# A change to a kernel

A Trainium2 kernel in Tile. Each change is traced through the code before it is run; then its result is given, and at the end why.

## The inputs

From the reference program:

~~~python
D_MODEL = 1024
BATCH = 1
SEQ = 256
DEPTH = 1
SB_HEADS = 8
SB_HEAD_DIM = 64
SB_WIDTH = SB_HEADS * SB_HEAD_DIM
DIFF_HEADS = 4
DIFF_HEAD_DIM = 64
DIFF_V_DIM = 2 * DIFF_HEAD_DIM
DIFF_QK_WIDTH = DIFF_HEADS * 2 * DIFF_HEAD_DIM
DIFF_V_WIDTH = DIFF_HEADS * DIFF_V_DIM
N_BRANCHES = 2
IN_WIDTH = 3 * SB_WIDTH + 2 * DIFF_QK_WIDTH + DIFF_V_WIDTH + N_BRANCHES * D_MODEL
Q_BLOCK = 128
N_EXPERTS = 32
TOP_K = 4
D_EXPERT = D_MODEL
SWIGLU_LIMIT = 7.0
SWIGLU_ALPHA = 1.702
RMS_EPS = 1e-6
N_MOD = 6
kernel_name = 'hybrid_sb_diffattn_moe_block'
_drawn_inputs = setup_inputs
def setup_inputs(seed: int = 0) -> dict:
    key = jax.random.key(seed)
    ks = jax.random.split(key, 24)
    D = D_MODEL
    L = DEPTH
    def nrm(k, shape, std):
        return jax.random.normal(k, shape, jnp.float32) * std
    return {
        'x': nrm(ks[0], (BATCH, SEQ, D), 1.0),
        'c': nrm(ks[1], (BATCH, D), 1.0),
        'w_mod': nrm(ks[2], (L, D, N_MOD * D), 0.5 * D ** -0.5),
        'b_mod': nrm(ks[3], (L, N_MOD * D), 0.01),
        'g_pre_mix': 1.0 + nrm(ks[4], (L, D), 0.05),
        'g_post_mix': 1.0 + nrm(ks[5], (L, D), 0.05),
        'w_in': nrm(ks[6], (L, D, IN_WIDTH), D ** -0.5),
        'lambda_q1': nrm(ks[7], (L, DIFF_HEAD_DIM), 0.1),
        'lambda_k1': nrm(ks[8], (L, DIFF_HEAD_DIM), 0.1),
        'lambda_q2': nrm(ks[9], (L, DIFF_HEAD_DIM), 0.1),
        'lambda_k2': nrm(ks[10], (L, DIFF_HEAD_DIM), 0.1),
        'g_subln': 1.0 + nrm(ks[11], (L, DIFF_V_DIM), 0.05),
        'w_branch_sb': nrm(ks[12], (L, SB_WIDTH, D), SB_WIDTH ** -0.5),
        'w_branch_diff': nrm(ks[13], (L, DIFF_V_WIDTH, D), DIFF_V_WIDTH ** -0.5),
        'w_out': nrm(ks[14], (L, D, D), D ** -0.5),
        'g_pre_ffn': 1.0 + nrm(ks[15], (L, D), 0.05),
        'g_post_ffn': 1.0 + nrm(ks[16], (L, D), 0.05),
        'w_router': nrm(ks[17], (L, D, N_EXPERTS), D ** -0.5),
        'b_router': nrm(ks[18], (L, N_EXPERTS), 0.01),
        'w_gate_up': nrm(ks[19], (L, N_EXPERTS, D, 2 * D_EXPERT), D ** -0.5),
        'b_gate_up': nrm(ks[20], (L, N_EXPERTS, 2 * D_EXPERT), 0.01),
        'w_down': nrm(ks[21], (L, N_EXPERTS, D_EXPERT, D), D_EXPERT ** -0.5),
        'b_down': nrm(ks[22], (L, N_EXPERTS, D), 0.01),
    }
def setup_inputs(seed=0):
    import zlib
    import numpy as np
    out = dict(_drawn_inputs(seed))
    spreads = {}
    factors = {'lambda_k1': 200.0,
     'lambda_q2': 8.0,
     'lambda_k2': 8.0,
     'g_post_ffn': 4.062,
     'b_router': 2.814,
     'b_gate_up': 8.0,
     'b_down': 8.0,
     'lambda_q1': 64.0}
    for name, (base, spread) in spreads.items():
        noise = np.random.default_rng([zlib.crc32(name.encode()), seed]).standard_normal(out[name].shape)
        drawn = base * np.exp(spread * noise) if base else spread * noise
        out[name] = __import__('jax').numpy.asarray(drawn.astype(out[name].dtype))
    for name, factor in factors.items():
        out[name] = (out[name] * factor).astype(out[name].dtype)
    return out
~~~

## The kernel

This version passes the check below. Parts that the changes do not touch are left out, as marked.

~~~python
from contextlib import ExitStack
import concourse.bass as bass
import concourse.tile as tile
from concourse import mybir
from concourse._compat import with_exitstack
FT = mybir.dt.float32
FR = mybir.dt.float32r
I32 = mybir.dt.int32
U32 = mybir.dt.uint32
AF = mybir.ActivationFunctionType
OP = mybir.AluOpType
AX = mybir.AxisListType
PSUM = bass.MemoryType.PSUM
D = 1024
S = 256
NK = D // 128
E = 32
TOPK = 4
EPS = 1e-6
LAM_INIT = 0.2
N_SPLIT = 2
EXP_LN = "natural_log_exp_and_others"
N_LATE = 6
CHUNKS = ((64, 32), (96, 32), (128, 64), (192, 64))
class Slots:
    def __init__(self, nc):
        self.nc = nc
        self.items = []
        self.queue = {}
        self.gone = set()
        self.pools = {}
        self.tiles = {}
        self.issued = 0
    def occupant(self, name, slot):
        self.queue.setdefault(slot, []).append(name)
    def add(self, src, shape, slot, pieces=1):
        self.items.append((src, shape, slot, pieces))
        self.occupant(len(self.items) - 1, slot)
        return len(self.items) - 1
    def ready(self, name, slot):
        q = self.queue[slot]
        at = q.index(name)
        return slot in self.pools and all(o in self.gone for o in q[:at])
    def pump(self):
        while self.issued < len(self.items):
# ... lines 46 to 48 left out
            t = self.pools[slot].tile([128] + list(shape), FT, name=f"w{slot}", tag=f"w{slot}")
# ... lines 50 to 56 left out
    def again(self, i, slot):
        src, shape, _, _ = self.items[i]
        self.tiles[i] = self.pools[slot].tile([128] + list(shape), FT, name=f"w{slot}", tag=f"w{slot}")
        self.nc.sync.dma_start(self.tiles[i], src)
    def data(self, name, slot, shape, dt=FT):
        assert self.ready(name, slot), name
        return self.pools[slot].tile(shape, dt, name=name, tag=f"w{slot}")
    def done(self, *names):
        self.gone.update(names)
        self.pump()
    def get(self, i):
        return self.tiles[i]
@with_exitstack
def hybrid_layer(ctx: ExitStack, tc: tile.TileContext, x, c, w_mod, b_mod, g_pre_mix, g_post_mix,
                 w_in, lambda_q1, lambda_k1, lambda_q2, lambda_k2, g_subln, w_branch_sb,
                 w_branch_diff, w_out, g_pre_ffn, g_post_ffn, w_router, b_router, w_gate_up,
                 b_gate_up, w_down, b_down, out):
    nc = tc.nc
    mm = nc.tensor.matmul
    W = Slots(nc)
    def rows_of(src, q, n):
        return src[q * n * 128:(q + 1) * n * 128].rearrange("(k p) f -> p k f", p=128)
    def mod_item(g, q, slot):
        c0, width = MODS[g]
        n = 4096 // width
        i_mod.setdefault(g, []).append(W.add(rows_of(w_mod[0, :, c0:c0 + width], q, n), (n, width), slot,
                                             2 if g in "ac" and q == 1 else 1))
    MODS = {"c": (1024, 1024), "a": (0, 1024), "g": (2048, 1024), "h": (3072, 1024), "s": (4096, 1024), "f": (5120, 1024)}
    i_mod, i_win = {}, []
# ... lines 86 to 90 left out
    for g in range(11):
        if g in mods_at:
            mod_item(*mods_at[g], 1 if g % 2 or g > 9 else 3)
        if g < 10:
            i_win.append(W.add(w_in[0, :, g * 512:(g + 1) * 512].rearrange("(k p) f -> p k f", p=128), (8, 512),
                               win_slot[g], 4 if g < 2 else 1))
        if g == 0:
            for q in range(2):
                mod_item("a", q, 2 + q)
    for name, slot in (("sb", 4), ("df", 5), ("gt", 6), ("yT", 7)):
        W.occupant(name, slot)
    i_br = [W.add([w[0, :, c0:c0 + 512].rearrange("(k p) f -> p k f", p=128) for w in (w_branch_sb, w_branch_diff)],
                  (8, 512), slot) for c0, slot in ((0, 4), (512, 2))]
    i_out = [W.add(rows_of(w_out[0], q, 4), (4, D), slot) for q, slot in ((0, 0), (1, 5))]
    i_moe = len(W.items)
    order = [3, 1, 4, 2, 6, 7, 0, 5, 8, 9]
    def moe_slot():
        return order[(len(W.items) - i_moe) % len(order)]
    i_gu, i_dn = {}, {}
    def gu_items(j):
        i_gu[j] = [W.add(rows_of(w_gate_up[0, j], q, 2), (2, 2048), moe_slot()) for q in range(4)]
    def dn_items(j):
        i_dn[j] = [W.add(rows_of(w_down[0, j], q, 4), (4, D), moe_slot(), (2, 4)[q] if j == E - 1 else 1)
                   for q in range(2)]
    for j in range(E):
        if 0 < j < E - 1:
            gu_items(j)
            dn_items(j - 1)
        elif j == 0:
            gu_items(j)
        else:
            dn_items(j - 1)
            gu_items(j)
            dn_items(j)
    early = ctx.enter_context(tc.tile_pool(name="early", bufs=1))
    for slot in range(8):
        W.pools[slot] = early
    keep = ctx.enter_context(tc.tile_pool(name="keep", bufs=1))
    small = ctx.enter_context(tc.tile_pool(name="small", bufs=2))
    nc.scalar.preload_act_table_set(EXP_LN)
    rows = keep.tile([89, 128], FT, name="rows")
    xt = keep.tile([128, 2, D], FT, name="xt")
    r0 = 0
    cuts = {}
    for name, src in (("c", c), ("b_mod", b_mod), ("g_pre_mix", g_pre_mix), ("g_post_mix", g_post_mix),
                      ("g_pre_ffn", g_pre_ffn), ("g_post_ffn", g_post_ffn), ("g_subln", g_subln)):
        n = src.shape[1] // 128
        nc.sync.dma_start(rows[r0:r0 + n, :], src.rearrange("o (r p) -> (o r) p", p=128))
        if name == "c":
            nc.sync.dma_start(xt, x[0].rearrange("(t p) d -> p t d", p=128))
        cuts[name] = r0
        r0 += n
    W.pump()
    ident = keep.tile([128, 128], FT, name="ident")
# ... lines 145 to 147 left out
    ones = keep.tile([128, 128], FT, name="ones")
    nc.vector.memset(ones, 1.0)
    eps = keep.tile([128, 1], FT, name="eps")
    nc.vector.memset(eps, EPS)
    iota = keep.tile([128, S], FT, name="iota")
    nc.gpsimd.iota(iota, pattern=[[1, S]], base=1, channel_multiplier=0, allow_small_or_imprecise_dtypes=True)
    cols = keep.tile([128, 89], FT, name="cols")
    modc = keep.tile([128, 48], FT, name="modc")
    af = keep.tile([128, NK], FT, name="af")
    bcol = keep.tile([128, E * 16], FT, name="bcol")
    br = keep.tile([128, E], FT, name="br")
    nc.gpsimd.dma_start(br, bass.AP(tensor=b_router.tensor, offset=b_router.offset, ap=[[0, 128], [1, E]]))
    ggf = keep.tile([128, NK], FT, name="ggf")
    comb = keep.tile([128, 2, E], FT, name="comb")
    rank = keep.tile([128, 2, E], FT, name="rank")
    cnt = keep.tile([1, 2, E + 1], I32, name="cnt")
    rs = keep.tile([128, 2], FT, name="rs")
    m8 = keep.tile([128, 2, 8], FT, name="m8")
    oh = keep.tile([128, 2, TOPK, E], FT, name="oh")
    msk = keep.tile([128, 2, E], FT, name="msk")
    def col(name, n=NK):
        return cols[:, cuts[name]:cuts[name] + n]
    state_act = {}
    def rstd_of(ssum, n, name, w=1):
        r = small.tile([128, w], FT, name=name + "_r")
        nc.scalar.activation(r, ssum, AF.Ln, bias=eps, scale=1.0 / n)
        state_act["exp"] = nc.scalar.activation(r, r, AF.Exp, scale=-0.5)
        return r
    class Mod:
        def __init__(self, g, psp, sbp, mtag, ptag, stag):
            self.g, self.psp, self.sbp, self.ptag, self.stag = g, psp, sbp, ptag, stag
            self.c0, self.width = MODS[g]
            self.w = self.width // 4
            self.ps = psp.tile([128, self.w], FT, name="ps_mod", tag=mtag)
        def step(self, q):
            n = 4096 // self.width
            wt = W.get(i_mod[self.g][q])
            for kk in range(n):
                k = q * n + kk
                for s in range(4):
                    mm(self.ps[32 * s:32 * s + 32, :], cact[:, k, :], wt[:, kk, self.w * s:self.w * (s + 1)],
                       start=(k == 0), stop=(k == NK - 1), skip_group_check=True)
            W.done(i_mod[self.g][q])
        def spread(self, k):
            wt = W.get(i_mod[self.g][k // 4])[:, k % 4, :]
            if k == 0:
                self.acc = self.sbp.tile([128, self.width], FT, name="mod_acc", tag="macc", bufs=1)
                nc.vector.tensor_scalar(self.acc, wt, sg[:, k:k + 1], None, op0=OP.mult)
            else:
                nc.vector.scalar_tensor_tensor(self.acc, wt, sg[:, k:k + 1], self.acc, op0=OP.mult, op1=OP.add)
            if k % 4 == 3:
                W.done(i_mod[self.g][k // 4])
        def gather_spread(self):
            for s in range(4):
                mm(self.ps[32 * s:32 * s + 32, :], ones[:, :32], self.acc[:, self.w * s:self.w * (s + 1)],
                   start=True, stop=True, skip_group_check=True)
            self.finish()
        def finish(self):
            rw = self.sbp.tile([128, self.w], FT, name="mod_rows", tag=self.stag)
            nc.vector.tensor_copy(rw, self.ps)
            nj = self.w // 128
            pt = self.psp.tile([128, nj, 128], FT, name="ps_modt", tag=self.ptag)
# ... lines 210 to 217 left out
    def mod(m):
        return modc[:, 8 * m:8 * m + 8]
    def bcast_row(dst, colt, psp, ptag):
        for h in range(2):
            pb = psp.tile([128, 4, 128], FT, name="ps_bc", tag=ptag)
            for j in range(4):
                k = 4 * h + j
                nc.tensor.transpose(pb[:, j, :], colt[:, k:k + 1].to_broadcast([128, 128]), ident)
            nc.vector.tensor_copy(dst[h], pb.rearrange("p a b -> p (a b)"))
    left = ExitStack()
    mq = left.enter_context(tc.tile_pool(name="mixl", bufs=1))
    def close_left():
        left.close()
        W.pools[8] = W.pools[9] = ctx.enter_context(tc.tile_pool(name="late", bufs=1))
        W.pump()
    with tc.tile_pool(name="mix", bufs=1, side="right") as mp, \
            tc.tile_pool(name="work", bufs=3, side="right") as wk, \
            tc.tile_pool(name="psp", bufs=3, space=PSUM) as psp, tc.tile_pool(name="psa", bufs=4, space=PSUM) as psa, \
            tc.tile_pool(name="psm", bufs=1, space=PSUM) as psm:
        def proj_ps(shape, name):
            return psp.tile(shape, FT, name=name, tag="p")
        def att_ps(shape, name):
            return psa.tile(shape, FT, name=name, tag="a")
        def wk3(shape, name, dt=FT):
            return wk.tile(shape, dt, name=name, tag="tc", bufs=3)
        cact = mp.tile([128, NK, 32], FT, name="cact")
        wra = mp.tile([128, NK, E], FT, name="wra")
        cst = mp.tile([128, E], FT, name="cst")
        sumi = mp.tile([128, E], FT, name="sumi")
        nc.vector.tensor_reduce(sumi, ident.rearrange("p (s e) -> p e s", e=E), AX.X, OP.add)
        wr = mp.tile([128, NK, E], FT, name="wr")
        nc.gpsimd.dma_start(wr, w_router[0].rearrange("(k p) e -> p k e", p=128))
        nuinc = mp.tile([128, 128], FT, name="nuinc")
# ... lines 251 to 253 left out
        ustr = mp.tile([128, 128], FT, name="ustr")
        nc.gpsimd.tensor_tensor(ustr, ones, nuinc, op=OP.add)
        nones = mp.tile([128, 128], FT, name="nones")
        nc.vector.memset(nones, -1.0)
        dist = mp.tile([128, 384], FT, name="dist")
# ... lines 259 to 265 left out
        lv = mp.tile([128, 4, 64], FT, name="lv")
# ... lines 267 to 269 left out
        for t in range(2):
            ss = small.tile([128, 1], FT, name="ss")
# ... lines 272 to 275 left out
        for k2 in range(4):
# ... lines 277 to 281 left out
            pys.append(py)
        W.done("y1")
        pc = psm.tile([128, 128], FT, name="ps_c", tag="m")
        nc.tensor.transpose(pc[:, :89], rows, ident[:89, :89])
        nc.vector.tensor_copy(cols, pc[:, :89])
        sg = mp.tile([128, NK], FT, name="sg")
# ... lines 288 to 292 left out
        def all_steps(g):
            m = Mod(g, psm, wk, "m", "m", "tc")
            for q in range(2):
                m.step(q)
            m.finish()
        am = mp.tile([128, NK], FT, name="am")
        hT = mq.tile([128, 2, NK, S], FR, name="hT", tag="hT")
        def make_h(bias):
            for k in range(NK):
                hx = wk3([128, S], "hx")
                if bias:
                    nc.scalar.activation(hx, pys[k // 2][:, k % 2, :], AF.Identity, bias=mod(0)[:, k:k + 1],
                                         scale=am[:, k:k + 1])
                else:
                    nc.scalar.activation(hx, pys[k // 2][:, k % 2, :], AF.Copy, scale=am[:, k:k + 1])
                nc.vector.tensor_copy(hT[:, 0, k, :], hx)
                state_act["h"] = nc.vector.tensor_tensor(hT[:, 1, k, :], hx, hT[:, 0, k, :].bitcast(FT),
                                                         op=OP.subtract)
        all_steps("c")
        nc.vector.scalar_tensor_tensor(am, mod(1), 1.0, col("g_pre_mix"), op0=OP.add, op1=OP.mult)
        make_h(False)
        def shift_share(w):
            sh = wk3([128, NK, 32], "sh")
            nc.vector.tensor_copy(sh, mod(0)[:, :, None].to_broadcast([128, NK, 32]))
            pb = psm.tile([128, 128], FT, name="ps_sh", tag="m")
# ... lines 318 to 323 left out
            pt = psm.tile([128, 128], FT, name="ps_sht", tag="m")
            nc.tensor.transpose(pt, rw, ident)
            share = mp.tile([128, 4], FT, name="share")
            nc.vector.tensor_copy(share, pt[:, 0:128:32])
            return share
        def split(w):
            hi = mq.tile(list(w.shape), FR, name="whi", tag="wh", bufs=N_SPLIT)
            lo = mq.tile(list(w.shape), FR, name="wlo", tag="wl", bufs=N_SPLIT)
            nc.scalar.copy(hi, w)
            nc.vector.tensor_tensor(lo, w, hi.bitcast(FT), op=OP.subtract)
            return hi, lo
        def passes(w_pair, x_pair):
            return ((w_pair[0], x_pair[0]), (w_pair[0], x_pair[1]), (w_pair[1], x_pair[0]))
# ... lines 337 to 341 left out
        def split_ahead(n):
            while state["next"] < len(quarters) and len(ready) < n:
                kind, g, q = quarters[state["next"]]
                item = {"win": i_win, "br": i_br, "out": i_out}[kind][g]
# ... lines 346 to 350 left out
                elif kind == "br":
                    w = wt[:, 4 * q[0]:4 * q[0] + 4, 256 * q[1]:256 * q[1] + 256]
                else:
                    w = wt[:, q // 2 * 2:q // 2 * 2 + 2, 512 * (q % 2):512 * (q % 2) + 512]
                ready.append(split(w))
                state["next"] += 1
                if q in (3, (1, 1)) and item != i_win[0]:
                    W.done(item)
        def next_quarter():
            split_ahead(N_SPLIT)
            return ready.pop(0)
        banks = {}
        def unit_T(g, q, evac, stack=None):
            if q == 0:
                banks[g] = [proj_ps([128, 2, S], "ps_p") for _ in range(2)]
            wp = next_quarter()
            if g == 0 and q == 3:
                stack.enter_context(tc.issue_after(state_act["mod"].ins))
            for f in range(4):
                ps = banks[g][f // 2]
                for kk in range(2):
                    k = 2 * q + kk
                    for i, (w, a) in enumerate(passes(wp, (0, 1))):
                        mm(ps[:, f % 2, :], w[:, kk, f * 128:(f + 1) * 128], hT[:, a, k, :],
                           start=(k == 0 and i == 0 and f % 2 == 0), stop=(k == NK - 1 and i == 2),
                           skip_group_check=True)
                if q == 3 and f % 2 and evac:
                    evac(f - 1, ps)
        def unit_V(g, q, dst):
# ... lines 380 to 382 left out
            for t in range(2):
                ps = banks[g][t]
                for kk in range(2):
                    k = 2 * q + kk
                    for i, (w, a) in enumerate(passes(wp, (0, 1))):
                        mm(ps, hT[:, a, k, t * 128:(t + 1) * 128], w[:, kk, :],
                           start=(k == 0 and i == 0), stop=(k == NK - 1 and i == 2), skip_group_check=True)
                if q == 3:
                    nc.vector.tensor_copy(dst[:, t, :], ps)
        def to(dst, scale=None):
            def evac(f0, ps):
                if f0:
                    nc.vector.tensor_scalar(dst[:, f0:f0 + 2, :], ps, scale or 1.0, None, op0=OP.mult)
                else:
                    nc.scalar.activation(dst[:, f0:f0 + 2, :], ps, AF.Copy, scale=scale or 1.0)
            return evac
        data = {}
        def unit(u):
            g, q = divmod(u, 4)
            if g == 0 and q == 0:
                sb = W.data("sb", 4, [128, 3, 4, S])
                data["sb"] = (sb[:, 0], sb[:, 1], sb[:, 2].rearrange("p (t a) s -> p t (a s)", t=2))
            if g == 3 and q == 0:
                df = W.data("df", 5, [128, 3, 4, S])
                data["df"] = (df[:, 0], df[:, 1], df[:, 2].rearrange("p (t a) s -> p t (a s)", t=2))
                yT = W.data("yT", 7, [128, 2, 2, 4, S], FR)
                data["ys"] = (yT[:, 0, 0], yT[:, 0, 1])
                data["yd"] = (yT[:, 1, 0], yT[:, 1, 1])
            if g == 6 and q == 0:
                data["gt"] = W.data("gt", 6, [128, 16, S])
            if g < 6:
                d = data["sb" if g < 3 else "df"][g % 3]
                if u < 4:
                    with ExitStack() as stack:
                        unit_T(g, q, None, stack)
                    if u == 2:
                        all_steps("a")
                    if u == 3:
                        share = shift_share(W.get(i_win[0]))
                        W.done(i_win[0])
                        make_h(True)
                        for f in range(4):
# ... lines 425 to 433 left out
        def diagonal(t):
            dg = t.rearrange("p (a b) -> p a b", b=128)[:, 0:3:2, :]
            nc.gpsimd.affine_select(out=dg, in_=dg, pattern=[[0, 2], [1, 128]], compare_op=OP.is_gt, fill=0.0,
                                    base=0, channel_multiplier=-1)
        def sb_z(hp):
            qs, ks, _ = data["sb"]
            pzs = [att_ps([128, 384], "ps_z") for _ in range(2)]
            for b in range(2):
                for s in range(2):
                    q = qs[64 * s:64 * s + 64, hp, 128 * b:]
                    kk = ks[64 * s:64 * s + 64, hp, 128 * b:128 * b + 128]
                    mm(pzs[s][:, 256 * b:256 + 128 * b], kk, q, start=(b == 0), stop=False, skip_group_check=True)
            rms = []
            for s in range(2):
                ab = wk.tile([128, 384], FT, name="ab", tag="ta", bufs=4)
# ... lines 449 to 451 left out
                rm = wk.tile([128, 384], FT, name="rm", tag="tb", bufs=2)
                nc.vector.scalar_tensor_tensor(rm, pzs[s], 0.0, ab, op0=OP.max, op1=OP.add)
                diagonal(rm)
                rms.append(rm)
            sbt[hp] = (pzs, rms)
        def sb_c(hp):
            pzs, rms = sbt[hp]
            aTs = []
            for pz, rm in zip(pzs, rms):
                mm(pz, nuinc, rm, start=False, stop=False, skip_group_check=True)
                mm(pz[:, 128:256], nones, rm[:, 256:384], start=False, stop=True, skip_group_check=True)
                aT = wk3([128, 384], "aT")
                nc.scalar.activation(aT, pz, AF.Exp)
                diagonal(aT)
                aTs.append(aT)
            sbt[hp] = aTs
        def sb_o(hp):
# ... lines 469 to 479 left out
            if hp == 3:
                W.done("sb")
        lp = mp.tile([128, 2, 64], FT, name="lp")
        ls = mp.tile([128, 2], FT, name="ls")
        lam = mp.tile([128, 1], FT, name="lam")
        gsub = mp.tile([128, 1], FT, name="gsub")
        def find_lambda():
            with tc.issue_after(state_act["h"].ins):
                nc.vector.tensor_tensor(lp, lv[:, 0:4:2, :], lv[:, 1:4:2, :], op=OP.mult)
            nc.vector.tensor_reduce(ls, lp, AX.X, OP.add)
            nc.scalar.activation(ls, ls, AF.Exp)
            nc.vector.tensor_tensor(lam, ls[:, 0:1], ls[:, 1:2], op=OP.subtract)
            nc.vector.tensor_scalar(lam, lam, LAM_INIT, None, op0=OP.add)
            nc.vector.tensor_scalar(gsub, col("g_subln", 1), 1.0 - LAM_INIT, None, op0=OP.mult)
        dft = {}
        cut = (slice(0, 128), slice(128, 384))
        def df_z(h):
            qd, kd, _ = data["df"]
            slope = 2.0 ** (-2.0 * (h + 1))
            mx = small.tile([128, 2, 2], FT, name="mx")
            sm = small.tile([128, 2, 2], FT, name="sm")
# ... lines 501 to 506 left out
            for s in range(2):
                z = wk.tile([128, 384], FT, name="z", tag="ta", bufs=4)
                nc.vector.scalar_tensor_tensor(z, dist, slope, pzs[s], op0=OP.mult, op1=OP.add)
                for qb in range(2):
                    nc.vector.tensor_reduce(mx[:, s, qb:qb + 1], z[:, cut[qb]], AX.X, OP.max, negate=True)
                for qb in range(2):
                    nc.scalar.activation(z[:, cut[qb]], z[:, cut[qb]], AF.Exp, bias=mx[:, s, qb:qb + 1],
# ... lines 514 to 522 left out
        def df_o(h):
# ... lines 524 to 528 left out
            wT = wk.tile([128, 384], FT, name="wT", tag="tb", bufs=2)
# ... lines 530 to 532 left out
            mm(po[:, 0, :], wT[:, 0:128], v0, start=True, stop=True, skip_group_check=True)
            mm(po[:, 1, :], wT[:, 128:256], v0, start=True, stop=False, skip_group_check=True)
            mm(po[:, 1, :], wT[:, 256:384], v1, start=False, stop=True, skip_group_check=True)
            od = wk3([128, 2, 128], "od")
            sd = small.tile([128, 2], FT, name="sd")
# ... lines 538 to 543 left out
            if h == 3:
                W.done("df")
        def df_t(h):
            od = dft[h]
            yd = data["yd"]
            pt = att_ps([128, S], "ps_ot")
            for qb in range(2):
                nc.tensor.transpose(pt[:, qb * 128:(qb + 1) * 128], od[:, qb, :], ident)
            nc.vector.tensor_scalar(yd[0][:, h, :], pt, gsub, None, op0=OP.mult)
            nc.vector.scalar_tensor_tensor(yd[1][:, h, :], pt, gsub, yd[0][:, h, :].bitcast(FT), op0=OP.mult,
                                           op1=OP.subtract)
        mods = {}
        def mod_step(g, k):
            if k == 0:
                mods[g] = Mod(g, psm, wk, "m", "m", "tc")
            mods[g].spread(k)
        def mod_part(g, q):
            if q == 0:
                mods[g] = Mod(g, psm, wk, "m", "m", "tc")
            mods[g].step(q)
            if q == 1:
                mods[g].finish()
        def mod_end(g):
            mods[g].gather_spread()
        def preload_exp_ln():
            nc.scalar.preload_act_table_set(EXP_LN)
        after = {}
        for u, f, *a in ((10, find_lambda), (11, sb_z, 0), (12, sb_z, 1), (13, sb_c, 0), (14, sb_o, 0), (15, sb_c, 1), (16, sb_z, 2),
                         (16, sb_o, 1), (18, sb_c, 2), (18, sb_z, 3), (19, sb_o, 2), (20, sb_c, 3), (22, sb_o, 3),
                         (23, df_z, 0), (25, df_z, 1), (26, df_o, 0), (28, df_t, 0), (28, df_o, 1), (29, df_z, 2),
                         (31, df_t, 1), (31, df_z, 3), (32, df_o, 2), (34, df_o, 3), (35, df_t, 2), (37, df_t, 3)):
            after.setdefault(u, []).append((f, a))
        for i in range(16):
            after.setdefault(7 + i, []).append((mod_step, ("gh"[i // 8], i % 8)))
            if i % 8 == 7:
                after.setdefault(9 + i, []).append((mod_end, ("gh"[i // 8],)))
        for i in range(4):
            after.setdefault((25, 29, 33, 39)[i], []).append((mod_part, ("sf"[i // 2], i % 2)))
        for u in range(40):
            unit(u)
            for f, a in after.get(u, []):
                f(*a)
        gt, ys, yd = data["gt"], data["ys"], data["yd"]
        with tc.issue_after(state_act["exp"].ins):
            for h in range(4):
                last = nc.scalar.activation(gt[:, 4 * h:4 * h + 4, :], gt[:, 4 * h:4 * h + 4, :], AF.Sigmoid)
        with tc.issue_after(last.ins):
            preload_exp_ln()
        gtm = [wk.tile([128, 512], FT, name="gtm", tag="ta", bufs=4) for _ in range(2)]
        ggm = mp.tile([128, NK], FT, name="ggm")
# ... lines 594 to 609 left out
        mg = mq.tile([128, 2, NK, S], FR, name="mg", tag="hT")
        for i2 in range(4):
            i0 = 2 * i2
            for b, y in enumerate((ys, yd)):
                wp = next_quarter()
                ps = proj_ps([128, 2, S], "ps_b")
                for a in range(2):
                    for k in range(4):
                        for i, (w, v) in enumerate(passes(wp, y)):
                            mm(ps[:, a, :], w[:, k, a * 128:(a + 1) * 128], v[:, k, :],
                               start=(k == 0 and i == 0), stop=(k == 3 and i == 2))
                g = gt[:, 8 * b + i0:8 * b + i0 + 2, :]
                nc.vector.tensor_tensor(g, ps, g, op=OP.mult)
# ... lines 623 to 625 left out
            nc.vector.tensor_tensor(mg[:, 1, i0:i0 + 2, :], g0, mg[:, 0, i0:i0 + 2, :].bitcast(FT), op=OP.subtract)
        W.done("gt", "yT")
        nc.vector.tensor_tensor(ggf, mod(5), col("g_post_ffn"), op=OP.mult)
        pso, pqs, xTs, tms, sss = {}, {}, {}, {}, {}
        pr = psm.tile([128, 2, E], FT, name="ps_r", tag="m")
        def out_unit(k2, h):
            if k2 == 0:
                for t in range(2):
                    pso[t, h] = att_ps([128, 512], "ps_out")
            wp = next_quarter()
            for t in range(2):
                for kk in range(2):
                    k = 2 * k2 + kk
                    for i, (w, a) in enumerate(passes(wp, (0, 1))):
                        mm(pso[t, h], mg[:, a, k, t * 128:(t + 1) * 128], w[:, kk, :],
                           start=(k == 0 and i == 0), stop=(k == NK - 1 and i == 2), skip_group_check=True)
        ss1 = small.tile([128, 2, 2], FT, name="ss1")
        ss2 = small.tile([128, 2, 2], FT, name="ss2")
        def out_half(t, h):
            if h == 0 and t:
                both = wk.tile([128, 2, 512], FT, name="tm2", tag="macc", bufs=1)
                tms[t, 0], tms[t, 1] = both[:, 0, :], both[:, 1, :]
            elif not t:
                tms[t, h] = wk.tile([128, 512], FT, name="tm", tag="ta", bufs=4)
            sq = wk3([128, 512], "sq")
            nc.scalar.activation(sq, pso[t, h], AF.Square, accum_out=ss1[:, h, t:t + 1])
            nc.vector.tensor_tensor(tms[t, h], pso[t, h], gtm[h], op=OP.mult)
        def total_rstd(ss, dst):
            st = small.tile([128, 2], FT, name="st")
            nc.vector.tensor_tensor(st, ss[:, 0, :], ss[:, 1, :], op=OP.add)
            nc.scalar.activation(dst, st, AF.Ln, bias=eps, scale=1.0 / D)
            nc.scalar.activation(dst, dst, AF.Exp, scale=-0.5)
        ro = small.tile([128, 2], FT, name="ro")
        def new_x(t, h):
            hs = slice(h * 512, (h + 1) * 512)
            nc.vector.scalar_tensor_tensor(xt[:, t, hs], tms[t, h], ro[:, t:t + 1], xt[:, t, hs], op0=OP.mult,
                                           op1=OP.add)
            nc.scalar.activation(pso[t, h], xt[:, t, hs], AF.Square, accum_out=ss2[:, h, t:t + 1])
        def route_T(t, h):
            px = proj_ps([128, 4, 128], "ps_x1")
            for j in range(4):
                k = 4 * h + j
                nc.tensor.transpose(px[:, j, :], xt[:, t, k * 128:(k + 1) * 128], ident)
            xTs[t, h] = wk3([128, 4, 128], "xT")
            if h:
                nc.scalar.copy(xTs[t, h], px)
            else:
                nc.vector.tensor_copy(xTs[t, h], px)
        def route_mm(t, h):
            if h == 0:
                pqs[t] = att_ps([128, 128], "ps_q")
            for s in range(4):
                mm(pqs[t][32 * s:32 * s + 32, :], wra[:, 4 * h + s, :], xTs[t, h][:, s, :], start=(h == 0),
                   stop=(h == 1), skip_group_check=True)
        def route_top(t):
# ... lines 681 to 684 left out
            lg = small.tile([128, E], FT, name="lg")
            nc.vector.scalar_tensor_tensor(lg, pl, rs[:, t:t + 1], cst, op0=OP.mult, op1=OP.add)
            ix = small.tile([128, 8], U32, name="ix")
            nc.vector.max(m8[:, t, :], lg)
            nc.vector.max_index(ix, m8[:, t, :], lg)
            ixf = small.tile([128, TOPK], FT, name="ixf")
# ... lines 691 to 694 left out
        def route_rank(t):
            mm(pr[:, t, :], ustr, msk[:, t, :], start=(t == 0), stop=True)
            if t == 0:
                mm(pr[:, 1, :], ones, msk[:, 0, :], start=True, stop=False)
            nc.vector.scalar_tensor_tensor(rank[:, t, :], pr[:, t, :], 1.0, msk[:, t, :], op0=OP.add, op1=OP.mult)
        for k2 in range(4):
# ... lines 701 to 721 left out
    mk = ctx.enter_context(tc.tile_pool(name="moe", bufs=1, side="right"))
    wk = ctx.enter_context(tc.tile_pool(name="ework", bufs=1, side="right"))
    dram = ctx.enter_context(tc.tile_pool(name="dram", bufs=1, space=bass.MemoryType.DRAM))
    aov = mk.tile([128, 256], FT, name="aov")
    aov_far = dram.tile([128, 1280], FT, name="aov_far")
    rp = mk
    bd = wk.tile([2 * E, 512], FT, name="bd", tag="guo")
    for h in range(2):
        nc.gpsimd.dma_start(bd[h * E:(h + 1) * E, :], b_down[0, :, h * 512:(h + 1) * 512])
    psy = ctx.enter_context(tc.tile_pool(name="psy", bufs=1, space=PSUM))
    pst = ctx.enter_context(tc.tile_pool(name="pst", bufs=2, space=PSUM))
    yps = [[psy.tile([128, 512], FT, name=f"y{t}{h}") for h in range(2)] for t in range(2)]
    def counts_and_weights():
        pn = pst.tile([1, E], FT, name="ps_n", tag="t")
        for t in range(2):
            mm(pn, ones[:, 0:1], msk[:, t, :], start=(t == 0), stop=(t == 1))
        cf = rp.tile([1, E + 2], FT, name="cf")
        nc.vector.memset(cf, 0.0)
        nc.vector.tensor_copy(cf[:, 1:E + 1], pn)
        nc.vector.tensor_copy(cnt[:, 0, :], cf[:, 1:E + 2])
        nc.vector.tensor_reduce(cf[:, E + 1:E + 2], cf[:, 1:1 + N_LATE], AX.X, OP.max)
        nc.vector.memset(cf[:, 1:1 + N_LATE], 0.0)
        nc.vector.tensor_tensor(cnt[:, 1, :], cf[:, 0:E + 1], cf[:, 1:E + 2], op=OP.max)
        pw = rp.tile([128, 2, TOPK], FT, name="pw")
        ng = rp.tile([128, 2], FT, name="ng")
        nc.vector.tensor_scalar(ng, m8[:, :, 0], -1.0, None, op0=OP.mult)
        sm4 = rp.tile([128, 2], FT, name="sm4")
        for t in range(2):
            nc.scalar.activation(pw[:, t, :], m8[:, t, :TOPK], AF.Exp, bias=ng[:, t:t + 1], accum_out=sm4[:, t:t + 1])
        nc.vector.reciprocal(sm4, sm4)
        nc.vector.tensor_tensor(pw, pw, sm4[:, :, None].to_broadcast([128, 2, TOPK]), op=OP.mult)
        for t in range(2):
            nc.vector.tensor_tensor(oh[:, t], oh[:, t], pw[:, t, :, None].to_broadcast([128, TOPK, E]), op=OP.mult)
            nc.vector.tensor_reduce(comb[:, t, :], oh[:, t].rearrange("p j e -> p e j"), AX.X, OP.add)
    psg = ctx.enter_context(tc.tile_pool(name="psg", bufs=1, space=PSUM))
    def modulated(dst, src, k):
        if k % 2:
            nc.scalar.activation(dst, src, AF.Identity, bias=bf[:, k:k + 1], scale=af[:, k:k + 1])
        else:
            nc.vector.tensor_scalar(dst, src, af[:, k:k + 1], bf[:, k:k + 1], op0=OP.mult, op1=OP.add)
    def gather(experts, s0, C, tag):
        n = len(experts)
        p = wk.tile([128, 2, n, C], FT, name="p", tag="p")
# ... lines 765 to 768 left out
        xe = wk.tile([128, NK, n, C], FT, name="xe", tag=tag)
        w = 2 if n * C > 128 else 4
        for k0 in range(0, NK, w):
            px = pst.tile([128, w, n * C], FT, name="ps_x", tag="t")
            for j in range(w):
                for t in range(2):
                    mm(px[:, j, :], xt[:, t, (k0 + j) * 128:(k0 + j + 1) * 128],
                       p[:, t].rearrange("p a b -> p (a b)"), start=(t == 0), stop=(t == 1))
            for j in range(w):
                k = k0 + j
                modulated(xe[:, k].rearrange("p a b -> p (a b)"), px[:, j, :], k)
        return xe
    def scatter_rows(e, s0, tag, bufs, C=64):
        n = 128 // C
        pw = wk.tile([128, 2, n, C], FT, name="pwt", tag="pwt")
        for t in range(2):
            nc.vector.tensor_scalar(pw[:, t], iota[:, None, s0:s0 + C].to_broadcast([128, n, C]),
                                    rank[:, t, e:e + 1], comb[:, t, e:e + 1], op0=OP.is_equal, op1=OP.mult)
        pp = pst.tile([128, S], FT, name="ps_s", tag="t")
        for t in range(2):
            nc.tensor.transpose(pp[:, t * 128:(t + 1) * 128], pw[:, t].rearrange("p a b -> p (a b)"), ident)
        st = wk.tile([128, S], FT, name="st_e", tag=tag, bufs=bufs)
        nc.scalar.copy(st, pp)
        return st
    def up_mm(e, C, xe, release=False):
        n = 128 // C
        nb = 4 // n
        pg = psg.tile([128, nb, 512], FT, name="ps_g", tag="g")
        for k in range(NK):
            wt = W.get(i_gu[e][k // 2])
            for b in range(nb):
                for s in range(n):
                    c0 = s * nb * 512 + b * 512
                    mm(pg[s * C:(s + 1) * C, b, :], xe[:, k, :], wt[:, k % 2, c0:c0 + 512],
                       start=(k == 0), stop=(k == NK - 1), skip_group_check=True)
            if release and k % 2:
                W.done(i_gu[e][k // 2])
        return pg
    def up_out(pg, b, tag, bufs):
        gu = wk.tile([128, 512], FT, name="gu", tag=tag, bufs=bufs)
        if b % 2:
            nc.vector.tensor_copy(gu, pg[:, b, :])
        else:
            nc.scalar.copy(gu, pg[:, b, :])
        return gu
    def up_act(e, C, b, gu, act):
        pt = pst.tile([128, 4, 128], FT, name="ps_t", tag="t")
        for j in range(4):
            nc.tensor.transpose(pt[:, j, :], gu[:, j * 128:(j + 1) * 128], ident)
        gate = wk.tile([128, 4, 64], FT, name="gate", tag="gate")
        up = wk.tile([128, 4, 64], FT, name="up", tag="up")
        sig = act[:, 4 * b:4 * b + 4, :]
        for m, dst in enumerate((gate, up)):
            b0 = e * 16 + 8 * m
            if C == 64:
                nc.vector.tensor_tensor(dst, pt[:, :, 64 * m:64 * m + 64],
                                        bcol[:, b0 + 4 * b:b0 + 4 * b + 4, None].to_broadcast([128, 4, 64]),
                                        op=OP.add)
            else:
                bias = bcol[:, b0:b0 + 8].rearrange("p (s j) -> p j s", j=4)
                nc.vector.tensor_tensor(dst.rearrange("p j (s c) -> p j s c", c=C),
# ... lines 830 to 832 left out
        nc.scalar.activation(sig, gate, AF.Sigmoid, scale=1.702)
        nc.vector.tensor_scalar(up, up, 7.0, -7.0, op0=OP.min, op1=OP.max)
        nc.vector.scalar_tensor_tensor(up, up, 1.0, gate, op0=OP.add, op1=OP.mult)
        nc.vector.tensor_tensor(sig, sig, up, op=OP.mult)
    def down_32(e, act, tag):
        pd = pst.tile([128, 512], FT, name="ps_d", tag="t")
        for k in range(NK):
            wt = W.get(i_dn[e][k // 4])
            a = act[:, k % 4, (k // 4) * 32:(k // 4) * 32 + 32]
            for h in range(2):
                c0 = 64 * h + 32 * (k % 2)
                mm(pd[c0:c0 + 32, :], a, wt[:, k % 4, h * 512:(h + 1) * 512], start=(k < 2), stop=(k >= NK - 2),
                   skip_group_check=True)
        dn = wk.tile([128, 512], FT, name="dn", tag=tag)
        nc.vector.tensor_copy(dn, pd)
        return dn
    def down(e, C, act, tag, release=False):
        nj = C // 8
        pd = pst.tile([128, 512], FT, name="ps_d", tag="t")
        for k in range(NK):
            wt = W.get(i_dn[e][k // 4])
            a = act[:, k % nj, (k // nj) * C:(k // nj) * C + C]
            for h in range(2):
                mm(pd[64 * h:64 * h + C, :], a, wt[:, k % 4, h * 512:(h + 1) * 512],
                   start=(k == 0), stop=(k == NK - 1), skip_group_check=True)
            if release and k % 4 == 3:
                W.done(i_dn[e][k // 4])
        dn = wk.tile([128, 512], FT, name="dn", tag=tag)
        if e < E - 1:
            nc.vector.tensor_copy(dn, pd)
        else:
            state_act["down"] = nc.scalar.copy(dn, pd)
        return dn
    def more_scatter(e, i, a):
        s0, C = CHUNKS[i]
        st = scatter_rows(e, s0, "so", 1, C)
        scatter(down(e, C, a, "guo") if C == 64 else down_32(e, a, "guo"), st)
    def scatter(dn, st, first=False):
        for t in range(2):
            for h in range(2):
                mm(yps[t][h], st[64 * h:64 * h + 64, t * 128:(t + 1) * 128], dn[64 * h:64 * h + 64, :],
                   start=first, stop=False, skip_group_check=True)
    def scatter_bias():
        c2 = wk.tile([128, 2, 2, E], FT, name="c2", tag="pwt")
        nc.vector.tensor_copy(c2, comb[:, :, None, :].to_broadcast([128, 2, 2, E]))
        pct = pst.tile([2 * E, S], FT, name="ps_ct", tag="t")
        for t in range(2):
            nc.tensor.transpose(pct[:, t * 128:(t + 1) * 128], c2[:, t].rearrange("p a e -> p (a e)"), ident)
        ct = wk.tile([2 * E, S], FT, name="ct", tag="so")
        nc.vector.tensor_copy(ct, pct)
        for t in range(2):
            for h in range(2):
                mm(yps[t][h], ct[h * E:(h + 1) * E, t * 128:(t + 1) * 128], bd[h * E:(h + 1) * E, :], start=False,
                   stop=False, skip_group_check=True)
    def chunk_act(i, write):
        s0, C = CHUNKS[i]
        if i == 0:
            return aov.rearrange("p (j m) -> p j m", m=64), None
        a = wk.tile([128, C // 8, 64], FT, name="ao", tag="xo")
        far = aov_far[:, (s0 - 96) * 8:(s0 - 96 + C) * 8].rearrange("p (j m) -> p j m", m=64)
        if not write:
            nc.scalar.dma_start(a, far)
        return a, far
    def more_down(e, i, count):
        s0, C = CHUNKS[i]
        with tc.If(count > s0):
            more_scatter(e, i, chunk_act(i, False)[0])
            if i + 1 < len(CHUNKS):
                more_down(e, i + 1, count)
    def more_up(e, i, count):
        s0, C = CHUNKS[i]
        with tc.If(count > s0):
            xo = gather([e], s0, C, "xo")[:, :, 0, :] if i else pairs[e // 2][:, :, e % 2, 64:96]
            pg = up_mm(e, C, xo)
            a, far = chunk_act(i, True)
            for b in range(C // 32):
                up_act(e, C, b, up_out(pg, b, "guo", 1), a)
            if far is not None:
                nc.scalar.dma_start(far, a)
            if i + 1 < len(CHUNKS):
                more_up(e, i + 1, count)
    def all_more(e, i, count):
        s0, C = CHUNKS[i]
        with tc.If(count > s0):
            if i == 0:
                for q in range(4):
                    W.again(i_gu[e][q], redo_slots[q])
                for q in range(2):
                    W.again(i_dn[e][q], redo_slots[4 + q])
            pg = up_mm(e, C, gather([e], s0, C, "xo")[:, :, 0, :])
            a = wk.tile([128, C // 8, 64], FT, name="ao", tag="xo")
            for b in range(C // 32):
                up_act(e, C, b, up_out(pg, b, "guo", 1), a)
            more_scatter(e, i, a)
            if i + 1 < len(CHUNKS):
                all_more(e, i + 1, count)
    def load_count(i, j):
        return nc.values_load(cnt[0:1, i, j:j + 1], min_val=0, max_val=S)
    redo_slots = [W.items[k][2] for k in i_gu[E - 1] + i_dn[E - 2]]
    free_slot = next(i for i in order if i not in redo_slots + [W.items[k][2] for k in i_dn[E - 1]])
    pairs, gus, acts, sts, dns = {}, {}, {}, {}, {}
    def gather_pair(j):
        pairs[j // 2] = gather([j, j + 1], 0, 64 if j < N_LATE else 96, "xe")
    def activate(j):
        acts[j] = wk.tile([128, 8, 64], FT, name="act", tag="act", bufs=2)
        for b in range(2):
            up_act(j, 64, b, gus[j][b], acts[j])
    for j in range(E):
        if j >= 2:
            scatter(dns[j - 2], sts[j - 2], j == 2)
        if j == 3:
            scatter_bias()
        if j % 2 == 0:
            gather_pair(j)
        if j:
            activate(j - 1)
        if j == E - 1:
            for e in (j - 1, j):
                sts[e] = scatter_rows(e, 0, "st_e", 2)
            gtf = W.pools[free_slot].tile([128, 2, 512], FT, name="gtf", tag=f"w{free_slot}")
            gtf = [gtf[:, h, :] for h in range(2)]
            bcast_row(gtf, ggf, pst, "t")
            dns[j - 1] = down(j - 1, 64, acts[j - 1], "dn")
        pg = up_mm(j, 64, pairs[j // 2][:, :, j % 2, 0:64], j < N_LATE)
        gus[j] = [up_out(pg, b, "gu", 2) for b in range(2)]
        if j == 0:
            counts_and_weights()
        elif j < E - 1:
            sts[j - 1] = scatter_rows(j - 1, 0, "st_e", 2)
            dns[j - 1] = down(j - 1, 64, acts[j - 1], "dn", j <= N_LATE)
        else:
            scatter(dns[j - 1], sts[j - 1])
            activate(j)
        if j >= N_LATE:
            with tc.If(load_count(1, j) > 64):
                if j > N_LATE:
                    more_down(j - 1, 0, load_count(0, j - 1))
                more_up(j, 0, load_count(0, j))
        W.done(*(i_gu[j] if j >= N_LATE else []), *(i_dn[j - 1] if j > N_LATE else []))
    with tc.If(load_count(1, E) > 64):
        more_down(E - 1, 0, load_count(0, E - 1))
        for e in range(N_LATE):
            all_more(e, 0, load_count(0, e))
    dns[E - 1] = down(E - 1, 64, acts[E - 1], "dn")
    with tc.issue_after(state_act["down"].ins):
        nc.scalar.preload_act_table_set(EXP_LN)
    scatter(dns[E - 1], sts[E - 1])
    for t in range(2):
        ss = small.tile([128, 2], FT, name="sso")
        tmp, sq = (W.pools[i].tile([128, 2, 512], FT, name="fin", tag=f"w{i}") for i in redo_slots[2 * t:2 * t + 2])
        for h in range(2):
            nc.scalar.activation(sq[:, h, :], yps[t][h], AF.Square, accum_out=ss[:, h:h + 1])
            nc.vector.tensor_tensor(tmp[:, h, :], yps[t][h], gtf[h], op=OP.mult)
        sa = small.tile([128, 1], FT, name="sa")
        nc.vector.tensor_tensor(sa, ss[:, 0:1], ss[:, 1:2], op=OP.add)
        r = rstd_of(sa, D, "rz")
        for h in range(2):
            hs = slice(h * 512, (h + 1) * 512)
            nc.vector.scalar_tensor_tensor(tmp[:, h, :], tmp[:, h, :], r, xt[:, t, hs], op0=OP.mult, op1=OP.add)
            eng = nc.sync if h else nc.scalar
            eng.dma_start(out[0, t * 128:(t + 1) * 128, hs], tmp[:, h, :])
_INS = ['x', 'c', 'w_mod', 'b_mod', 'g_pre_mix', 'g_post_mix', 'w_in', 'lambda_q1', 'lambda_k1', 'lambda_q2',
        'lambda_k2', 'g_subln', 'w_branch_sb', 'w_branch_diff', 'w_out', 'g_pre_ffn', 'g_post_ffn', 'w_router',
        'b_router', 'w_gate_up', 'b_gate_up', 'w_down', 'b_down']
_OUTS = [((1, S, D), 'float32')]
def kernel(**inputs):
# ... lines 999 to 1002 left out
    from concourse.bass_utils import run_bass_kernel_spmd as _run
    nc = _bacc.Bacc("TRN2", target_bir_lowering=False, num_devices=1)
    arrays, args = {}, []
    for name in _INS:
        a = _np.ascontiguousarray(inputs[name])
        arrays[f"in_{name}_dram"] = a
        args.append(nc.dram_tensor(f"in_{name}_dram", a.shape, _mybir.dt.from_np(a.dtype), kind="ExternalInput").ap())
    for i, (shape, dtype) in enumerate(_OUTS):
        dt = _mybir.dt.from_np(_np.dtype(dtype))
        args.append(nc.dram_tensor(f"out_{i}_dram", shape, dt, kind="ExternalOutput").ap())
    with _tile.TileContext(nc) as tc:
        hybrid_layer(tc, *args)
    r = _run(nc, [arrays], core_ids=[0])
# ... lines 1016 to 1018 left out
~~~

## The check

Each version is built for the chip and then run in the instruction-level simulator with its race detector on. The run must end, and the outputs must be finite and agree with the reference within bounds. A version can fail by a data race, a semaphore race, a deadlock, NaN or inf, wrong values, a read of memory that it has not written, or a refusal by the build. The simulator fills memory that was never written with NaN and refuses most reads of bytes that still belong to an earlier tile. Tile gives a tile its slot at its first write; tiles of one tag take their slots in the order in which the code first writes them, while other ready work may be reordered; a deadlock over slots is found when the kernel is built.

## Change 1, to the kernel above

~~~diff
--- before.py
+++ after.py
@@ -107,8 +107,9 @@
     def moe_slot():
         return order[(len(W.items) - i_moe) % len(order)]
     i_gu, i_dn = {}, {}
-    def gu_items(j):
-        i_gu[j] = [W.add(rows_of(w_gate_up[0, j], q, 2), (2, 2048), moe_slot()) for q in range(4)]
+    def gu_items(j, qs=range(4)):
+        i_gu.setdefault(j, []).extend(W.add(rows_of(w_gate_up[0, j], q, 2), (2, 2048), moe_slot(),
+                                            2 if j == E - 1 and q == 3 else 1) for q in qs)
     def dn_items(j):
         i_dn[j] = [W.add(rows_of(w_down[0, j], q, 4), (4, D), moe_slot(), (2, 4)[q] if j == E - 1 else 1)
                    for q in range(2)]
@@ -119,8 +120,9 @@
         elif j == 0:
             gu_items(j)
         else:
+            gu_items(j, range(2))
             dn_items(j - 1)
-            gu_items(j)
+            gu_items(j, range(2, 4))
             dn_items(j)
     early = ctx.enter_context(tc.tile_pool(name="early", bufs=1))
     for slot in range(8):
@@ -740,6 +742,7 @@
         nc.vector.tensor_copy(cf[:, 1:E + 1], pn)
         nc.vector.tensor_copy(cnt[:, 0, :], cf[:, 1:E + 2])
         nc.vector.tensor_reduce(cf[:, E + 1:E + 2], cf[:, 1:1 + N_LATE], AX.X, OP.max)
+        nc.vector.tensor_tensor(cf[:, E + 1:E + 2], cf[:, E + 1:E + 2], cf[:, E - 1:E], op=OP.max)
         nc.vector.memset(cf[:, 1:1 + N_LATE], 0.0)
         nc.vector.tensor_tensor(cnt[:, 1, :], cf[:, 0:E + 1], cf[:, 1:E + 2], op=OP.max)
         pw = rp.tile([128, 2, TOPK], FT, name="pw")
@@ -790,11 +793,12 @@
         st = wk.tile([128, S], FT, name="st_e", tag=tag, bufs=bufs)
         nc.scalar.copy(st, pp)
         return st
-    def up_mm(e, C, xe, release=False):
+    def up_mm(e, C, xe, release=False, pg=None, ks=range(NK)):
         n = 128 // C
         nb = 4 // n
-        pg = psg.tile([128, nb, 512], FT, name="ps_g", tag="g")
-        for k in range(NK):
+        if pg is None:
+            pg = psg.tile([128, nb, 512], FT, name="ps_g", tag="g")
+        for k in ks:
             wt = W.get(i_gu[e][k // 2])
             for b in range(nb):
                 for s in range(n):
@@ -946,33 +950,39 @@
             gather_pair(j)
         if j:
             activate(j - 1)
-        if j == E - 1:
+        xe = pairs[j // 2][:, :, j % 2, 0:64]
+        if j < E - 1:
+            pg = up_mm(j, 64, xe, j < N_LATE)
+        else:
             for e in (j - 1, j):
                 sts[e] = scatter_rows(e, 0, "st_e", 2)
             gtf = W.pools[free_slot].tile([128, 2, 512], FT, name="gtf", tag=f"w{free_slot}")
             gtf = [gtf[:, h, :] for h in range(2)]
             bcast_row(gtf, ggf, pst, "t")
+            pg = up_mm(j, 64, xe, ks=range(NK // 2))
             dns[j - 1] = down(j - 1, 64, acts[j - 1], "dn")
-        pg = up_mm(j, 64, pairs[j // 2][:, :, j % 2, 0:64], j < N_LATE)
+            scatter(dns[j - 1], sts[j - 1])
+            up_mm(j, 64, xe, pg=pg, ks=range(NK // 2, NK))
         gus[j] = [up_out(pg, b, "gu", 2) for b in range(2)]
         if j == 0:
             counts_and_weights()
         elif j < E - 1:
             sts[j - 1] = scatter_rows(j - 1, 0, "st_e", 2)
             dns[j - 1] = down(j - 1, 64, acts[j - 1], "dn", j <= N_LATE)
-        else:
-            scatter(dns[j - 1], sts[j - 1])
-            activate(j)
-        if j >= N_LATE:
+        if N_LATE <= j < E - 1:
             with tc.If(load_count(1, j) > 64):
                 if j > N_LATE:
                     more_down(j - 1, 0, load_count(0, j - 1))
                 more_up(j, 0, load_count(0, j))
-        W.done(*(i_gu[j] if j >= N_LATE else []), *(i_dn[j - 1] if j > N_LATE else []))
+        if j < E - 1:
+            W.done(*(i_gu[j] if j >= N_LATE else []), *(i_dn[j - 1] if j > N_LATE else []))
     with tc.If(load_count(1, E) > 64):
+        more_down(E - 2, 0, load_count(0, E - 2))
+        more_up(E - 1, 0, load_count(0, E - 1))
         more_down(E - 1, 0, load_count(0, E - 1))
         for e in range(N_LATE):
             all_more(e, 0, load_count(0, e))
+    activate(E - 1)
     dns[E - 1] = down(E - 1, 64, acts[E - 1], "dn")
     with tc.issue_after(state_act["down"].ins):
         nc.scalar.preload_act_table_set(EXP_LN)
~~~

### Trace

1. The hunks in order.
- `gu_items` takes `qs`; the last expert's quarter 3 gets `pieces` 2.
- Item order for j = 31 becomes gu q0, q1, dn[30], gu q2, q3, dn[31]. This moves the `w{slot}` tags of gu q0, q1 and dn[30].
- `counts_and_weights`: one VectorE max folds `cf[:, E-1:E]` into `cf[:, E+1]`.
- `up_mm` takes `pg` and `ks`; PSUM tag "g", pool `psg`, bufs 1.
- j = 31: up matmuls k 0..3, then `down(30)` and `scatter(30)`, then k 4..7. The If of j = 31 and its `W.done` are removed. `activate(31)` moves after the last If, which gains `more_down(30)` and `more_up(31)`. Tags touched include gu, act, dn, st_e, t, g, xe, xo, guo, and `aov`.

2. Slots. MoE item m gets `order[m % 10]`, order = [3,1,4,2,6,7,0,5,8,9]. j = 0 adds m 0..3, and each j from 1 to 30 adds six: gu[j] at 6j-2..6j+1, dn[j-1] at 6j+2, 6j+3. For j = 1: gu 4..7, dn[0] 8, 9. For j = 30: gu[30] 178..181, dn[29] 182, 183. For j = 31 now: gu q0, q1 = 184, 185 (slots 6, 7); dn[30] = 186, 187 (slots 0, 5); gu q2, q3 = 188, 189 (slots 8, 9); dn[31] = 190, 191 (slots 3, 1).
Previous occupants, ten items back:
- 184 and 185 follow 174 and 175, gu[29] (172..175), released at the end of j = 29.
- 186 and 187 follow 176 and 177, dn[28], also released at j = 29.
- 188..191 follow gu[30], released by `W.done` at the end of j = 30, which still runs since 30 < 31.

Does dropping `W.done` at j = 31 starve a load? No item follows 191, so every tile exists before j = 31 calls `W.get`. The body of `pump` is partly left out.

3. `redo_slots` = gu[31] + dn[30] = [6,7,8,9,0,5]. dn[31] holds 3 and 1. `free_slot` skips 3 and 1 and takes 4, whose last item is 182 (dn[29]), read by `down(29)` and `more_down(29)` at j = 30, before `gtf` is written. `W.again` takes redo slots inside `all_more`. In the final If, `more_down(30)` and `more_up(31)` come first and are the last readers of dn[30] and gu[31]. After the If only `down(31)` reads weights, from slots 3 and 1, which are outside the redo list. `fin` uses slots 6, 7, 8, 9, whose readers are all earlier. No slot cycle forms.

4. `pieces` = 2 on shape (2, 2048). The leading extent 2 divides by 2. Other items use 2 or 4 pieces on extent 4 and 4 on extent 8. The cutting lines in `pump` are left out. dn[31] q1 has extent 4 in 4 pieces, the same ratio of one row block per piece.

5. The gate value. `cf[1+e]` holds the count of expert e, so `cf[:, E-1:E]` = cf[31] is the count of expert 30. After the new line cf[33] = max(counts 0..5, count 30). `cnt[1, j]` = max(cf[j], cf[j+1]), so `cnt[1, 32]` = max(count 31, cf[33]). The final If therefore opens when any of experts 0..5, 30, 31 exceeds 64, which covers all four calls inside. cf[33] is written by the `tensor_reduce` one line above and cf[31] by the copy from `pn`. Both operands are SBUF, partition 0, fp32. The neighbours on VectorE are the reduce before and the memset of cf[1:7] after, which does not overlap cf[31] or cf[33]. The Trainium skill, "VectorE: DVE Perf Modes", warns that a same-engine read after write needs a semaphore. Tile tracks `cf` as a pool tile and emits that wait. `cnt[:, 0, :]` is copied before cf[33] changes, and only indices up to 31 are loaded from row 0.

6. The split accumulation. `pg` is [128, 2, 512] fp32, two banks. `start=(k == 0)` fires only in the first call, per bank b and per partition half s. Does anything between clear the bits of those banks? `down(30)` writes `pd` in `pst`. `scatter` writes `yps` in `psy`. The Trainium skill, "PSUM — Partial Sum Buffer", states that `first_mm` clears only the bank holding its output. `pg` stays live until `up_out`, so no other tile shares its banks. k 4..7 reads `i_gu[31][2]` and `[3]`; `extend` keeps index equal to q. The sum stays complete. Bank total remains 4 + 2 + 2 = 8.

7. Tag "t" and "dn" at j = 31. `pd` is copied to `dn` by VectorE (30 < 31) and freed. `dn` has bufs 1; dns[29] was read by `scatter` at the top of j = 31. st_e has bufs 2: sts[29] is read at the top as well, so sts[30] and sts[31] both fit. sts[31] is held across the final If, which uses tag "so" and leaves st_e alone.

8. Does the moved `activate(31)` still find its input? gus[31] has tag "gu", bufs 2, written before the If. Inside the If, `up_out` is called with "guo", so the two gu slots are untouched. `up_act` after the If takes "t", "gate" and "up", whose tiles inside the If are finished there. acts[31] takes the act slot of acts[29], last read at j = 30. `down(31)` follows and reads it after the write.

9. Overflow order. `aov` and `aov_far` hold expert 30's overflow from `more_up(30)` at j = 30, gated by `cnt[1, 30]` = max(count 29, count 30). In the final If, `more_down(30)` reads them, `more_up(31)` overwrites them, and `more_down(31)` reads them. The removed If held the first two in the same order. Its boundary wait goes with it, but all three accesses name the tiles `aov` and `aov_far`, so dependency edges are recorded between these sibling If blocks. With count 30 at or below 64, `more_down(30)` is skipped by `count > s0`, so nothing stale is read. `more_up(31, 0)` reads `pairs[15][:, :, 1, 64:96]`, tag "xe", gathered with C = 96 at j = 30. No later gather uses "xe"; the overflow gathers use "xo". Its `up_mm` needs tag "g", which `up_out` released before the If. It reads gu[31] tiles before `again` replaces `W.tiles`.

10. Table sets and `yps`. `activate(31)` runs Sigmoid on ScalarE before `down(31)`, whose `scalar.copy` anchors `preload_act_table_set(EXP_LN)`. The copy depends on `pd`, which depends on acts[31], so the preload still follows every Sigmoid. All `yps` matmuls after j = 2 use `start=False`. Three `load_count` calls now sit inside the final If, against the same kind of call already there, and one If is gone. The Trainium skill does not say how many registers the builder can hold for these.

11. Weighing. No certain fault follows from the printed lines. The remaining doubts, in order of meeting, are a build refusal over registers or the unseen `pieces` cut, then an ordering gap on `aov_far` among sibling blocks. The riskiest new access is `more_up(E - 1, ...)` writing `aov` between two readers in one If. It is closed by the order of those three lines on tracked tiles and by the added max on `cf[:, E + 1:E + 2]`. The forecast is a pass.

Verdict before the run: it passes the check (chance of passing: 85 in 100).

### Result

The version deadlocked.

~~~text
DeadlockException: Deadlock detected!
Tile w6_19722 (needed by I-19721, BassTileConditionalBlock from kernel.py::920) is waiting for a slot of tag 'w6' (without tag= or offset=, a tile's tag is its name) of pool 'early' (bufs=1); all of that tag's slots are held by w6_18275.
If the tiles on a line above must be live at the same time, raise bufs= for their tag or give some of them another tag.
  line 1023, in kernel: with _tile.TileContext(nc) as tc:
~~~

## Trying a fix

The message stops at `with tc.If(count > s0):` in `all_more`: block I-19721 needs w6_19722, and w6_18275 holds the only slot. `redo_slots` begins with slot 6, so the waiting tile is made by `W.again` for expert 0, and the holder is quarter 0 of expert 31. The added call `more_up(E - 1, 0, ...)` reads that holder inside the same outer If, which is scheduled as one unit; a tile from outside is likely given back only after that unit. `more_down(E - 2, ...)` does the same to slots 0 and 5. A repair that keeps the single If must take no slot there that is held by a tile from outside which the If still reads. Six slots are needed and too few others are free. Loading into the existing tiles of `i_gu[E - 1]` and `i_dn[E - 2]` keeps the single If and mends all six.

~~~diff
--- before.py
+++ after.py
@@ -55,8 +55,7 @@
             self.tiles[self.issued] = t
             self.issued += 1
-    def again(self, i, slot):
-        src, shape, _, _ = self.items[i]
-        self.tiles[i] = self.pools[slot].tile([128] + list(shape), FT, name=f"w{slot}", tag=f"w{slot}")
-        self.nc.sync.dma_start(self.tiles[i], src)
+    def again(self, i, host):
+        self.tiles[i] = self.tiles[host]
+        self.nc.sync.dma_start(self.tiles[i], self.items[i][0])
     def data(self, name, slot, shape, dt=FT):
         assert self.ready(name, slot), name
@@ -921,7 +920,7 @@
             if i == 0:
                 for q in range(4):
-                    W.again(i_gu[e][q], redo_slots[q])
+                    W.again(i_gu[e][q], i_gu[E - 1][q])
                 for q in range(2):
-                    W.again(i_dn[e][q], redo_slots[4 + q])
+                    W.again(i_dn[e][q], i_dn[E - 2][q])
             pg = up_mm(e, C, gather([e], s0, C, "xo")[:, :, 0, :])
             a = wk.tile([128, C // 8, 64], FT, name="ao", tag="xo")
~~~

No weight tile is allocated inside the final If any more, so none of the six slots can block it. Shapes agree: (2, 2048) for gate and up, (4, D) for down. Every read for experts 30 and 31 comes before the overwriting loads in program order, and the tracked tiles order them. The `fin` tiles wait until after the If. New risks are ordering across nested Ifs and registers for the extra counts; the space total is unchanged. A pass is likely. Chance of passing: 84 in 100.

The patched version passed the check.

The run confirms that the deadlock is gone and that no second fault shows under the check; the patched version was not run on a chip. The patch cures the fault for the check and keeps the single final If with all its calls. It gives up separate tiles for the reloaded weights: they overwrite the gate and up weights of expert 31 and the down weights of expert 30. The sentence "Every read for experts 30 and 31 comes before the overwriting loads" holds for those six tiles only: `down(31)` reads its weights after the If, from slots 3 and 1, which no reload writes. The `i_gu` and `i_dn` edits were not tested apart.

## Why change 1 failed

The message's words "needed by" a `BassTileConditionalBlock` show that the slot is demanded for a conditional block as a whole. Tile schedules all that stands inside an If as one unit, so with `bufs=1` a tile from outside whose last reader lies in the enclosing If cannot make room within it. In the original kernel the last readers of gu[31] and dn[30] stood in the separate If of j = 31, which ended before the redo block.

On a chip. The build stops while the instructions are being ordered, so no program exists and nothing reaches a chip.

The trace in hindsight. Step 3 went wrong: "In the final If, `more_down(30)` and `more_up(31)` come first and are the last readers of dn[30] and gu[31]", closing with "No slot cycle forms." The closing claim is the false one. The quoted line order and the slot numbers are right. It assumed, without checking, that a tile written outside an If is released partway through that If once its last reader has run.

The printed code showed the conflict: `early` and `late` have `bufs=1`, `W.again` allocated tag `w{slot}` inside the block, and the diff moved the readers of those same slots into that block. Step 9 noted that the removed If's "boundary wait goes with it" but tested that loss only on `aov` and `aov_far`; for the weights it checked line order alone ("It reads gu[31] tiles before `again` replaces `W.tiles`"). That line order is what the patched version relies on, now that its reloads take no new slot.

Step 10 miscounted: the change adds two `load_count` calls to the final If, which then holds nine, not three. Step 11 then ranked `aov` as the riskiest access. Its opening claim, "No certain fault follows from the printed lines", is false.

To carry over. When two `tc.If` blocks are merged, or reads are moved into one, list each tag allocated inside the resulting block and check whether a tile of that tag, written before the block, is still read inside it. Where such tiles hold all of the tag's slots, as one does with `bufs=1`, that pairing deadlocks the build whatever the line order within the block.
